# Retiming of the RWKV block pipeline: Gram products split by scan direction, with new time slots for the chain, inverse, transposed-factor and finish stages

A Trainium2 kernel in Tile, reviewed for correctness before it was run.

## The reference

~~~python
import jax, jax.numpy as jnp
from jax import lax
import numpy as np
D_MODEL = 2048
BATCH = 1
SEQ = 256
DEPTH = 2
N_MIXERS = 2
EXPAND = 2
BRANCH = EXPAND * D_MODEL
HEAD = 64
R_HEADS = BRANCH // HEAD
LORA_DECAY = 96
LORA_ICLR = 96
SHIFT_COLS = 3 * BRANCH + 2 * LORA_DECAY + 2 * LORA_ICLR
R_IN_COLS = SHIFT_COLS + BRANCH
CHUNK = 128
G_GROUPS = 16
G_GROUP_W = BRANCH // G_GROUPS
N_RWKV = (DEPTH + 1) // 2
N_GMLP = DEPTH // 2
RMS_EPS = 1e-5
LN_EPS = 1e-5
GN_EPS = 64e-5
kernel_name = "bidir_rwkv7_sgu_interleaved"
def rms_norm(x, g):
    xf = x.astype(jnp.float32)
    y = xf * lax.rsqrt(jnp.mean(xf * xf, axis=-1, keepdims=True) + RMS_EPS)
    return (y * g.astype(jnp.float32)).astype(x.dtype)
def layer_norm(x, g, b):
    xf = x.astype(jnp.float32)
    mu = jnp.mean(xf, axis=-1, keepdims=True)
    var = jnp.mean(jnp.square(xf - mu), axis=-1, keepdims=True)
    y = (xf - mu) * lax.rsqrt(var + LN_EPS)
    return (y * g.astype(jnp.float32) + b.astype(jnp.float32)).astype(x.dtype)
def shift_prev(z):
    return jnp.pad(z[:, :-1], ((0, 0), (1, 0), (0, 0)))
def shift_next(z):
    return jnp.pad(z[:, 1:], ((0, 0), (0, 1), (0, 0)))
def wkv_scan(r, w, k, v, a, b, reverse):
    Bsz, T, H, N = r.shape
    xs = tuple(jnp.moveaxis(t.astype(jnp.float32), 1, 0) for t in (r, w, k, v, a, b))
    def step(S, inp):
        r_t, w_t, k_t, v_t, a_t, b_t = inp
        sa = jnp.einsum('bhvk,bhk->bhv', S, a_t)
        S = (S * w_t[:, :, None, :]
             + sa[..., None] * b_t[:, :, None, :]
             + v_t[..., None] * k_t[:, :, None, :])
        y = jnp.einsum('bhvk,bhk->bhv', S, r_t)
        return S, y
    S0 = jnp.zeros((Bsz, H, N, N), jnp.float32)
    _, ys = lax.scan(step, S0, xs, reverse=reverse)
    return jnp.moveaxis(ys, 0, 1)
def rwkv7_bidir_mixer(h, w_in, mu_prev, mu_next, w0, w_up, a0, a_up, k_k, k_a, r_k,
                      ln_w, ln_b, w_out):
    Bsz, T, _ = h.shape
    z = h @ w_in
    zs, gate = z[..., :SHIFT_COLS], z[..., SHIFT_COLS:]
    zs = zs + mu_prev * (shift_prev(zs) - zs) + mu_next * (shift_next(zs) - zs)
    r, k, v, dw, da = jnp.split(
        zs, [BRANCH, 2 * BRANCH, 3 * BRANCH, 3 * BRANCH + 2 * LORA_DECAY], axis=-1)
    dw = dw.reshape(Bsz, T, 2, LORA_DECAY)
    da = da.reshape(Bsz, T, 2, LORA_ICLR)
    heads = lambda t: t.reshape(Bsz, T, R_HEADS, HEAD)
    kk = heads(k * k_k).astype(jnp.float32)
    kk = kk / jnp.maximum(jnp.linalg.norm(kk, axis=-1, keepdims=True), 1e-12)
    rh, vh = heads(r), heads(v)
    y = 0.0
    bonus = 0.0
    for d, rev in ((0, False), (1, True)):
        wll = -jax.nn.softplus(-(w0[d] + jnp.tanh(dw[:, :, d]) @ w_up[d])) - 0.5
        decay = jnp.exp(-jnp.exp(wll.astype(jnp.float32)))
        a_d = jax.nn.sigmoid(a0[d] + da[:, :, d] @ a_up[d])
        k_d = k * (1.0 + (a_d - 1.0) * k_a)
        a_h = heads(a_d).astype(jnp.float32)
        kd_h = heads(k_d)
        y = y + wkv_scan(rh, heads(decay), kd_h, vh, -kk, kk * a_h, rev)
        bonus = bonus + jnp.sum(rh * kd_h * r_k, axis=-1, keepdims=True) * vh
    mu = jnp.mean(y, axis=-1, keepdims=True)
    var = jnp.mean(jnp.square(y - mu), axis=-1, keepdims=True)
    yn = ((y - mu) * lax.rsqrt(var + GN_EPS)).reshape(Bsz, T, BRANCH)
    yn = (yn * ln_w.astype(jnp.float32) + ln_b.astype(jnp.float32)).astype(h.dtype)
    out = yn + bonus.reshape(Bsz, T, BRANCH)
    return (out * jax.nn.silu(gate)) @ w_out
def chunked_sgu_mixer(h, w_in, ln_g, ln_b, w_s, b_s, w_out):
    Bsz, T, _ = h.shape
    u, v, gate = jnp.split(h @ w_in, 3, axis=-1)
    u = jax.nn.gelu(u)
    v = layer_norm(jax.nn.gelu(v), ln_g, ln_b)
    vc = v.reshape(Bsz, T // CHUNK, CHUNK, G_GROUPS, G_GROUP_W)
    s = jnp.einsum('gij,bcjgd->bcigd', w_s, vc) + b_s.T[:, :, None]
    s = s.reshape(Bsz, T, BRANCH)
    return (u * s * jax.nn.silu(gate)) @ w_out
def setup_inputs(seed: int = 0) -> dict:
    key = jax.random.key(seed)
    ks = jax.random.split(key, 24)
    f = jnp.float32
    D, E = D_MODEL, BRANCH
    nrm = lambda k, shape, s: jax.random.normal(k, shape, f) * s
    return {
        "x": nrm(ks[0], (BATCH, SEQ, D), 1.0),
        "norm_g": 1.0 + nrm(ks[1], (DEPTH, D), 0.02),
        "final_norm_g": 1.0 + nrm(ks[2], (D,), 0.02),
        "rwkv_w_in": nrm(ks[3], (N_RWKV, D, R_IN_COLS), D ** -0.5),
        "rwkv_mu_prev": jax.random.uniform(ks[4], (N_RWKV, SHIFT_COLS), f, 0.0, 0.5),
        "rwkv_mu_next": jax.random.uniform(ks[5], (N_RWKV, SHIFT_COLS), f, 0.0, 0.5),
        "rwkv_w0": nrm(ks[6], (N_RWKV, 2, E), 0.5),
        "rwkv_w_up": nrm(ks[7], (N_RWKV, 2, LORA_DECAY, E), LORA_DECAY ** -0.5),
        "rwkv_a0": nrm(ks[8], (N_RWKV, 2, E), 0.1),
        "rwkv_a_up": nrm(ks[9], (N_RWKV, 2, LORA_ICLR, E), LORA_ICLR ** -0.5),
        "rwkv_k_k": 0.85 + nrm(ks[10], (N_RWKV, E), 0.02),
        "rwkv_k_a": 1.0 + nrm(ks[11], (N_RWKV, E), 0.02),
        "rwkv_r_k": nrm(ks[12], (N_RWKV, R_HEADS, HEAD), 0.1),
        "rwkv_ln_w": 1.0 + nrm(ks[13], (N_RWKV, E), 0.02),
        "rwkv_ln_b": nrm(ks[14], (N_RWKV, E), 0.02),
        "rwkv_w_out": nrm(ks[15], (N_RWKV, E, D), E ** -0.5),
        "gmlp_w_in": nrm(ks[16], (N_GMLP, D, 3 * E), D ** -0.5),
        "gmlp_ln_g": 1.0 + nrm(ks[17], (N_GMLP, E), 0.02),
        "gmlp_ln_b": nrm(ks[18], (N_GMLP, E), 0.02),
        "gmlp_w_s": nrm(ks[19], (N_GMLP, G_GROUPS, CHUNK, CHUNK), CHUNK ** -0.5),
        "gmlp_b_s": 1.0 + nrm(ks[20], (N_GMLP, G_GROUPS, CHUNK), 0.02),
        "gmlp_w_out": nrm(ks[21], (N_GMLP, E, D), E ** -0.5),
    }
def reference(x, norm_g, final_norm_g,
              rwkv_w_in, rwkv_mu_prev, rwkv_mu_next, rwkv_w0, rwkv_w_up, rwkv_a0, rwkv_a_up,
              rwkv_k_k, rwkv_k_a, rwkv_r_k, rwkv_ln_w, rwkv_ln_b, rwkv_w_out,
              gmlp_w_in, gmlp_ln_g, gmlp_ln_b, gmlp_w_s, gmlp_b_s, gmlp_w_out):
    h = x
    for i in range(DEPTH):
        z = rms_norm(h, norm_g[i])
        j = i // N_MIXERS
        if i % N_MIXERS == 0:
            y = rwkv7_bidir_mixer(z, rwkv_w_in[j], rwkv_mu_prev[j], rwkv_mu_next[j],
                                  rwkv_w0[j], rwkv_w_up[j], rwkv_a0[j], rwkv_a_up[j],
                                  rwkv_k_k[j], rwkv_k_a[j], rwkv_r_k[j],
                                  rwkv_ln_w[j], rwkv_ln_b[j], rwkv_w_out[j])
        else:
            y = chunked_sgu_mixer(z, gmlp_w_in[j], gmlp_ln_g[j], gmlp_ln_b[j],
                                  gmlp_w_s[j], gmlp_b_s[j], gmlp_w_out[j])
        h = h + y
    return rms_norm(h, final_norm_g)
_first_inputs = setup_inputs
def setup_inputs(seed=0):
    import zlib
    import numpy as np
    out = dict(_first_inputs(seed))
    spreads = {}
    factors = {'final_norm_g': 2.772,
     'rwkv_k_k': 8.0,
     'rwkv_k_a': 3.47,
     'rwkv_ln_w': 4.927,
     'rwkv_ln_b': 4.78,
     'gmlp_ln_g': 8.0,
     'gmlp_ln_b': 8.0,
     'gmlp_b_s': 8.0}
    for name, (base, spread) in spreads.items():
        noise = np.random.default_rng([zlib.crc32(name.encode()), seed]).standard_normal(out[name].shape)
        drawn = base * np.exp(spread * noise) if base else spread * noise
        out[name] = __import__('jax').numpy.asarray(drawn.astype(out[name].dtype))
    for name, factor in factors.items():
        out[name] = (out[name] * factor).astype(out[name].dtype)
    return out
_narrow_inputs = setup_inputs
def setup_inputs(seed=0):
    out = dict(_narrow_inputs(seed))
    wider = {'final_norm_g': 3.11,
     'rwkv_k_k': 6.9,
     'gmlp_ln_g': 5.61,
     'gmlp_ln_b': 5.49,
     'gmlp_b_s': 5.62}
    for name, times in wider.items():
        mean = out[name].mean()
        out[name] = (mean + times * (out[name] - mean)).astype(out[name].dtype)
    return out
_drawn_inputs = setup_inputs
def setup_inputs(seed=0):
    import zlib
    import numpy as np
    out = dict(_drawn_inputs(seed))
    spreads = {}
    factors = {}
    for name, (base, spread) in spreads.items():
        noise = np.random.default_rng([zlib.crc32(name.encode()), seed]).standard_normal(out[name].shape)
        drawn = base * np.exp(spread * noise) if base else spread * noise
        out[name] = __import__('jax').numpy.asarray(drawn.astype(out[name].dtype))
    for name, factor in factors.items():
        out[name] = (out[name] * factor).astype(out[name].dtype)
    return out
~~~

## The kernel before

This version passed the check below.

Parts that the change does not touch are left out, as marked.

~~~python
import math
from collections import deque
from contextlib import ExitStack
from functools import partial
import concourse.bass as bass
import concourse.tile as tile
from concourse import mybir
from concourse.masks import make_identity
F32 = mybir.dt.float32
F32R = mybir.dt.float32r
AF = mybir.ActivationFunctionType
ALU = mybir.AluOpType
PSUM = bass.MemoryType.PSUM
DRAM = bass.MemoryType.DRAM
RMS_EPS = 1e-5
LN_EPS = 1e-5
GN_EPS = 64e-5
def trunk(tc, x, norm_g, final_norm_g, w_in, mu_prev, mu_next, w0, w_up, a0, a_up, k_k, k_a, r_k,
          ln_w, ln_b, w_out, g_w_in, g_ln_g, g_ln_b, g_w_s, g_b_s, g_w_out, out):
    nc = tc.nc
    V, S, G, PE = nc.vector, nc.scalar, nc.gpsimd, nc.tensor
    P = 128
    T = x.shape[1]
    D = x.shape[2]
    KT = D // P
    E = w_out.shape[1]
    NCT = E // P
    NB = NCT // 2
    LR = w_up.shape[2]
    SHIFT = mu_prev.shape[1]
    C = 64
    NC = T // C
    TT = T // P
# ... lines 34 to 38 left out
    cp = top.enter_context(tc.tile_pool(name="cp", bufs=1))
    zp = top.enter_context(tc.tile_pool(name="zp", bufs=1))
    dp = top.enter_context(tc.tile_pool(name="dp", bufs=1, space=DRAM))
    wp = top.enter_context(tc.tile_pool(name="wp", bufs=3))
    raw_pools = [wp]
    RAW = 1024
    PERIOD, CT, TSUB, TBT, TEO, TUP = 78.0, 11.0, 50.0, 36.0, 1.2, 43.0
    EB, DK, LAST = 2, 4, 8
    psm = top.enter_context(tc.tile_pool(name="psm", bufs=1, space=PSUM))
    def sm(name, tag="pg", bufs=2):
        return psm.tile([P, 512], F32, tag=tag, name=name, bufs=bufs)
    n0 = ExitStack()
    n0p = n0.enter_context(tc.tile_pool(name="n0", bufs=1))
    xv = x2.rearrange("(t p) d -> p t d", p=P)
    xt = [n0p.tile([P, D], F32, name=f"xt{tt}") for tt in range(TT)]
# ... lines 54 to 56 left out
    ident = cp.tile([P, P], F32, name="ident")
    make_identity(nc, ident)
    halfpow = cp.tile([P, 8], F32, name="halfpow")
    G.memset(halfpow, -0.5)
    bones = cp.tile([P, 2], F32, name="bones")
# ... lines 62 to 64 left out
    ones2 = cp.tile([P, 2, 64], F32, name="ones2")
# ... lines 66 to 68 left out
    def rms(ssq, name, pool, eng):
        n = ssq.shape[1]
        rstd = pool.tile([P, n], F32, name=name)
# ... lines 72 to 74 left out
    def square_sums(src, d0, part, pool, name):
        for tt in range(TT):
            junk = pool.tile([P, 512], F32, tag="junk", name=f"junk_{name}{d0}_{tt}", bufs=1)
            S.activation(junk, src[tt], AF.Square, accum_out=part[:, tt, d0 // 512:d0 // 512 + 1])
    def total(part, name, pool):
        ssq = pool.tile([P, part.shape[1]], F32, name=name)
        V.tensor_reduce(ssq, part, mybir.AxisListType.X, ALU.add)
        return ssq
    HD = D // 2
    part0 = n0p.tile([P, TT, 3], F32, name="part0")
    G.memset(part0, 0.0)
    for i in range(2):
        for tt in range(TT):
            cols = HD if (i, tt) != (1, TT - 1) else HD // 2
            junk = n0p.tile([P, HD], F32, tag="junk", name=f"junk_n0{i}_{tt}")
            S.activation(junk[:, :cols], xt[tt][:, i * HD:i * HD + cols], AF.Square, accum_out=part0[:, tt, i:i + 1])
    rest = xt[TT - 1][:, HD + HD // 2:]
    junk = n0p.tile([P, HD // 2], F32, name="junk_n02")
    V.scalar_tensor_tensor(junk, rest, 1.0, rest, ALU.mult, ALU.mult, accum_out=part0[:, TT - 1, 2:3])
    rstd0 = rms(total(part0, "ssq0", n0p), "rstd0", n0p, V)
    diag0 = [n0p.tile([P, P], F32, name=f"diag0{tt}") for tt in range(TT)]
# ... lines 96 to 98 left out
    def raw_tile(name):
        raw_pools.append(raw_pools.pop(0))
        return raw_pools[0].tile([P, RAW], F32, tag="raw", name=f"raw_{name}", bufs=2)
    def want(src, a, b, name, into=None):
        queue.append((src, a, b, name, into))
    latest = [None, None]
    def convert(src, a, b, name, into):
# ... lines 106 to 117 left out
        else:
            hi, lo = [three(wp.tile([P, RAW], F32R, tag=f"w{t}", name=f"w{t}_{name}")) for t in ("hi", "lo")]
# ... lines 120 to 122 left out
    def prefetch():
        while queue and len(ready) < 3:
            ready.append(convert(*queue.popleft()))
    def fetch():
        prefetch()
        return ready.popleft()
    def mm3(acc, a, b, first, last):
        PE.matmul(acc, a[0], b[0], start=first, stop=False, skip_group_check=True)
        PE.matmul(acc, a[0], b[1], start=False, stop=False, skip_group_check=True)
        PE.matmul(acc, a[1], b[0], start=False, stop=last, skip_group_check=True)
    def run(steps):
        for _ in steps:
# ... lines 135 to 152 left out
    def acc_pair(name):
        return sm(name, "acc").rearrange("p (i t) -> p i t", i=2)
    n3 = 3 * NCT
    want_cols(w_in, n3 * P, 4 * LR, "lora")
# ... lines 157 to 164 left out
    pc = cp.tile([P, ncols], F32, name="pc")
    col = {}
    o = 0
    with tc.tile_pool(name="pr", bufs=6) as pr:
        groups, cur, n = [], [], 0
        for name, a in plist:
            if n + a.shape[0] > P:
                groups.append(cur)
                cur, n = [], 0
            cur.append((name, a))
            n += a.shape[0]
        groups.append(cur)
        for gi, grp in enumerate(groups):
            if gi == 1:
                prefetch()
            n = sum(a.shape[0] for _, a in grp)
            st = pr.tile([P, P], F32, tag="st", name=f"st{gi}")
            r0 = 0
            for name, a in grp:
                nc.sync.dma_start(st[r0:r0 + a.shape[0], :], a)
                col[name] = pc[:, o + r0:o + r0 + a.shape[0]]
                r0 += a.shape[0]
            pt = sm(f"pt{gi}", ("pc", "yp")[gi % 2], 1)
            PE.transpose(pt[:, :n], st[:n, :], ident[:n, :n])
            V.tensor_copy(pc[:, o:o + n], pt[:, :n])
            o += n
        lst = pr.tile([8, LR], F32, name="lst")
        nc.sync.dma_start(lst[0:4, :], mu_prev[0, n3 * P:SHIFT].rearrange("(r p) -> r p", p=LR))
        nc.sync.dma_start(lst[4:8, :], mu_next[0, n3 * P:SHIFT].rearrange("(r p) -> r p", p=LR))
        pt = sm("ptl", "pc", 1)
        PE.transpose(pt[:LR, :8], lst, ident[:8, :8])
        lmu = cp.tile([LR, 8], F32, name="lmu")
        V.tensor_copy(lmu, pt[:LR, :8])
# ... lines 198 to 200 left out
    def one_minus(name, a, b, p):
        t = cp.tile([p, a.shape[1]], F32, name=name)
# ... lines 203 to 210 left out
    kab = cp.tile([P, NCT], F32, name="kab")
    V.tensor_scalar(kab, kah, -1.0, 1.0, ALU.mult, ALU.add)
    oT0 = dp.tile([E, T], F32, name="oT0")
    zT = (zp.tile([P, KT, T], F32R, tag="zh", name="zh"), zp.tile([P, KT, T], F32R, tag="zl", name="zl"))
# ... lines 215 to 221 left out
    for k in range(KT):
        pt = sm(f"pt_n0{k}", ("pg", "acc")[k % 2])[:, :T]
        for tt in range(TT):
            ts_, xk = slice(tt * P, (tt + 1) * P), xt[tt][:, k * P:(k + 1) * P]
            if k < DK:
                PE.matmul(pt[:, ts_], xk, diag0[tt], start=True, stop=True)
            else:
                PE.transpose(pt[:, ts_], xk, ident)
        split_tile(zT, k, pt, col["ng"][:, 0:KT])
    n0.close()
    ph = ExitStack()
    c2 = ph.enter_context(tc.tile_pool(name="c2", bufs=1, reuse_waits="tile"))
    fr = ph.enter_context(tc.tile_pool(name="fr", bufs=1, reuse_waits="tile"))
    se = ph.enter_context(tc.tile_pool(name="se", bufs=1, reuse_waits="tile"))
    sc = ph.enter_context(tc.tile_pool(name="sc", bufs=1, reuse_waits="tile"))
    H = [slice(0, 64), slice(64, 128)]
    smask = c2.tile([P, T + 1], F32, name="smask")
    G.memset(smask, 1.0)
    G.memset(smask[:, 0:T + 1:C], 0.0)
    gmask = c2.tile([P, 2, 2, C], F32, name="gmask")
    brow = c2.tile([P, 1], F32, name="brow")
    for rows_, key in ((H[0], False), (H[1], True)):
        G.memset(brow[rows_], 1.0 if key else -0.5)
        G.memset(gmask[rows_], 1.0 if key else -0.5)
        for d in range(2):
            for q in range(2):
# ... lines 248 to 250 left out
                elif d == 1 and key:
                    base, chan, step = -C, 1, 1
                gm = gmask[rows_, d, q]
                G.affine_select(out=gm, in_=gm, pattern=[[step, C]], base=base, channel_multiplier=chan,
                                compare_op=ALU.is_ge, fill=0.0)
    diag = c2.tile([P, 16, 2], F32, name="diag")
# ... lines 257 to 262 left out
    TTs = c2.tile([P, 2, 16, C], F32, name="TTs")
    G.memset(TTs, 0.0)
    RC = c2.tile([P, 2, 16, C], F32, name="RC")
    G.memset(RC[64:128], 0.0)
    LT = [c2.tile([LR, 4, T], F32R, name=f"LT{t}") for t in "hl"]
    NL = 4 * LR // P
    lpair = [sm(f"lacc{i}", ("pf", "pq")[i], 1).rearrange("p (i t) -> p i t", i=2) for i in range(2)]
    laccs = [lpair[i // 2][:, i % 2] for i in range(NL)]
    segment = dict(r=0, k=E, v=2 * E, g=SHIFT)
    plan = []
    for p in range(NB + 1):
        plan.append([(s, b) for s, b in (("k", p), ("r", p), ("u", p), ("v", p - 1), ("g", p - 1)) if 0 <= b < NB])
    for todo in plan:
        for s, b in todo:
# ... lines 277 to 282 left out
    def low_rank():
        la = [fr.tile([P, 2, T], F32, tag="TA", name=f"la{i}", bufs=2) for i in range(2)]
        lr = [fr.tile([P, 2, T], F32, tag="TH", name=f"lr{i}", bufs=2) for i in range(2)]
# ... lines 286 to 314 left out
    def head_sums(src, name):
        ps = sm(name, "pf", 1)[:, :TT * 4].rearrange("p (t h) -> p t h", h=4)
        for cl in range(2):
            for tt in range(TT):
                PE.matmul(ps[:, tt, 2 * cl:2 * cl + 2], src[:, cl, tt * P:(tt + 1) * P], bones, start=True, stop=True)
        return ps
    def head_bcast(src, name, tag, bufs, ex):
        S.copy(ex.rearrange("p t h n -> p (t h) n"),
               src.rearrange("p t h -> p (t h)").unsqueeze(2).to_broadcast([P, TT * 4, 64]))
        ps = sm(name, tag, bufs).rearrange("p (c t) -> p c t", c=2)
        for cl in range(2):
            for tt in range(TT):
                PE.transpose(ps[:, cl, tt * P:(tt + 1) * P],
                             ex[:, tt, 2 * cl:2 * cl + 2].rearrange("p h n -> p (h n)"), ident)
        return ps
    def scan_order(v, d, natural=False):
        if d == 0:
            return v
        return v[:, ::-1] if natural else v[:, ::-1, ::-1]
    def tok(t):
        return t.rearrange("p l (c t) -> p (l c) t", t=C)
    MT = PERIOD / 16
    dt = 4 * MT / KT
    def mains(todo, st):
        slot = dict(k=0, r=4, g=12, v=8) if "k" in dict(todo) else dict(v=0, g=4)
        last = -4
        for s, b in todo:
            if s == "u":
                st[b]["wu"] = fetch()
                continue
            last = max(last + 4, slot[s])
# ... lines 346 to 349 left out
            if s == "g":
                SG = fr.tile([P, 2, T], F32, tag="SG", name=f"SG{b}", bufs=2)
                S.activation(SG, acc, AF.Tanh, scale=0.5)
                V.scalar_tensor_tensor(SG, SG, 1.0, acc, ALU.add, ALU.mult)
                st[b]["SG"] = SG
            elif s == "v":
                Vt = fr.tile([P, 2, T], F32, tag="Vt", name=f"Vt{b}", bufs=2)
                shifted(acc, Vt, b, 2)
                st[b]["Vt"] = Vt
            else:
                t = fr.tile([P, 2, T], F32, tag=f"{s}t", name=f"{s}t{b}")
                shifted(acc, t, b, dict(r=0, k=1)[s])
                st[b][dict(r="Rt", k="Kt")[s]] = t
        if ("g", NB - 1) in todo:
            yield 12 * MT
            for i, _ in enumerate(early_first()):
                yield 12 * MT + i
    def factors(b, f):
# ... lines 368 to 371 left out
        SQ = fr.tile([P, 2, T], F32, tag="SS", name=f"SQ{b}")
# ... lines 373 to 375 left out
        n2 = fr.tile([P, TT, 4], F32, tag="n2", name=f"n2_{b}")
        V.tensor_scalar(n2, head_sums(SQ, f"hs_k{b}"), 1e-24, None, ALU.max)
        rn = fr.tile([P, TT, 4], F32, tag="rn", name=f"rn{b}")
        G.tensor_tensor(rn.rearrange("p a b -> p (a b)"), n2.rearrange("p a b -> p (a b)"), halfpow, ALU.pow)
        yield t0 + 8
        rnb = head_bcast(rn, f"hb_k{b}", "pf", 1, fr.tile([P, TT, 4, 64], F32, tag="SS", name=f"exk{b}"))
        yield t0 + 12
        NK = fr.tile([P, 2, T], F32, tag="NK", name=f"NK{b}")
        for cl in range(2):
            V.scalar_tensor_tensor(NK[:, cl], Kt[:, cl], nkkc[:, cts[cl]:cts[cl] + 1], rnb[:, cl], ALU.mult, ALU.mult)
        PA = sc.tile([P, NC, 2, 2], F32, tag="PA", name=f"PA{b}", bufs=3)
        AR = sc.tile([P, 2, 2, NC, 2, C], F32, tag="AR", name=f"AR{b}", bufs=2)
        yield TUP
        _, wh, wl = f["wu"]
        ups = []
        for d in range(2):
            th = fr.tile([P, 2, T], F32, tag="TH", name=f"TH{b}_{d}", bufs=2)
            ta = fr.tile([P, 2, T], F32, tag="TA", name=f"TA{b}_{d}", bufs=2)
            for wi, (dst, hb) in enumerate(((th, hw0), (ta, ha0))):
                up = sm(f"up{b}_{d}_{wi}", "pf", 1).rearrange("p (c t) -> p c t", c=2)
                i = 2 * wi + d
                for cl in range(2):
                    cs = slice(cl * P, (cl + 1) * P)
                    mm3(up[:, cl], (wh[:, i, cs], wl[:, i, cs]), (LT[0][:, i], LT[1][:, i]), cl == 0, True)
                for cl in range(2):
                    S.activation(dst[:, cl], up[:, cl], AF.Tanh, scale=0.5, bias=hb[d][:, cts[cl]:cts[cl] + 1])
                yield TUP + 2 * (2 * d + wi + 1)
            ups.append((th, ta))
        KD = []
        eng = G if b < EB else V
        for d in range(2):
            t = (TUP + 4, PERIOD * 0.7)[d]
            yield t
            th, ta = ups[d]
            S.activation(th, th, AF.Identity, bias=1.0)
            yield t + 1
            ss = fr.tile([P, 2 * T], F32, tag="SS", name=f"SS{b}_{d}")
# ... lines 413 to 418 left out
            et = fr.tile([P, 2, NC, C + 1], F32, tag="Et", name=f"Et{b}_{d}")
# ... lines 420 to 429 left out
            pe = et[:, :, :, C] if d == 0 else et[:, ::-1, ::-1, 0]
            G.tensor_copy(PA[:, :, d, :], pe.rearrange("p l c -> p c l"))
            yield t + 4
            for cl in range(2):
                j = cts[cl]
                S.activation(th[:, cl], ta[:, cl], AF.Identity, scale=kah[:, j:j + 1], bias=kab[:, j:j + 1])
            eng.tensor_tensor(th, th, Kt, ALU.mult)
            yield t + 6
            V.scalar_tensor_tensor(ta, ta, 1.0, NK, ALU.add, ALU.mult)
            if d == 0:
                yield PERIOD * 0.6
                BK = se.tile([P, 2, 2, NC, 2, C], F32, tag="BK", name=f"BK{b}")
            def slot(q, natural):
                return scan_order(BK[:, d].rearrange("p l c q t -> p (l c) q t")[:, :, q], d, natural)
            V.tensor_tensor(slot(0, False), tok(ta), sv, ALU.mult)
            eng.tensor_tensor(slot(1, True), tok(th), sv, ALU.mult)
            V.tensor_tensor(scan_order(AR[:, d, :, :, 0].rearrange("p l c t -> p (l c) t"), d), tok(NK), e_ex, ALU.mult)
            yield PERIOD * (0.63, 0.9)[d]
            V.tensor_tensor(scan_order(AR[:, d, :, :, 1].rearrange("p l c t -> p (l c) t"), d, True), tok(f["Rt"]), e_in,
                            ALU.mult)
            KD.append(th)
        eng.tensor_tensor(KD[0], KD[0], KD[1], ALU.add)
        yield PERIOD * 0.94
        BQ = fr.tile([P, 2, T], F32, tag="BQ", name=f"BQ{b}", bufs=2)
        for cl in range(2):
            V.scalar_tensor_tensor(BQ[:, cl], f["Rt"][:, cl], col["rk"][:, cts[cl]:cts[cl] + 1], KD[0][:, cl],
                                   ALU.mult, ALU.mult)
        f.update(PA=PA, AR=AR, BK=BK, BQ=BQ)
    def grams(b, f):
        AR, BK = f["AR"], f["BK"]
        Gs = sc.tile([P, 2, 16, 2 * C], F32, tag="Gs", name=f"Gs{b}", bufs=2)
        for d in range(2):
            for cl in range(2):
                gp = [sm(f"gp{b}_{h}{d}{cl}").rearrange("p (c q t) -> p c q t", c=NC, q=2) for h in range(2)]
                for c in range(NC):
                    for h in range(2):
                        PE.matmul(gp[h][:, c].rearrange("p q t -> p (q t)"),
                                  BK[H[h], d, cl, c].rearrange("p q t -> p (q t)"),
                                  AR[H[h], d, cl, c].rearrange("p q t -> p (q t)"), start=True, stop=True)
                u0 = (d * 2 + cl) * NC
                for h in range(2):
                    V.tensor_tensor(Gs[:, h, u0:u0 + NC], gp[h].rearrange("p c q t -> p c (q t)"),
                                    gmask[:, d].rearrange("p q t -> p (q t)").unsqueeze(1).to_broadcast([P, NC, 2 * C]),
                                    ALU.mult)
                yield 4 * (d * 2 + cl + 1)
        f["Gs"] = Gs
    def transposed_factors(b, f):
        yield TBT
        BK = f["BK"]
        BT = sc.tile([P, 2, 16, C], F32, tag="BT", name=f"BT{b}")
        for d in range(2):
            for cl in range(2):
                u0 = (d * 2 + cl) * NC
                bp = sm(f"bp{b}_{d}{cl}").rearrange("p (c k) -> p c k", k=P)
                for c in range(NC):
                    PE.transpose(bp[:, c], BK[:, d, cl, c].rearrange("p q t -> p (q t)"), ident)
                S.mul(BT[:, :, u0:u0 + NC], bp.rearrange("p c (h k) -> p h c k", h=2), brow)
                yield TBT + 2 + d * 2 + cl
        f["BT"] = BT
    def inverses(b, f):
        Gs, AR = f["Gs"], f["AR"]
        def lane(name):
            return se.tile([P, 16 * 33], F32, tag="ln", name=f"{name}{b}", bufs=3)
        Dt = lane("Dt")[:, :512].rearrange("p (t u) -> p t u", u=16)
        NQ = sc.tile([P, 16, 32], F32, tag="vy", name=f"NQ{b}", bufs=2)
        for h in range(2):
            for q in range(2):
                r0 = h * 64 + q * 32
                S.copy(Dt[r0:r0 + 32].rearrange("p t u -> p u t"), Gs[q * 32:q * 32 + 32, h, :, q * 32:q * 32 + 32])
            S.copy(NQ[h * 64:h * 64 + 32], Gs[0:32, h, :, 32:64])
        yield 18
        La = se.tile([P, 32, 32], F32, tag="La", name=f"La{b}")
        V.transpose(La, Dt.unsqueeze(2).to_broadcast([P, 32, 2, 16]))
        xs = lane("X")
        G.memset(xs[:, :512], 0.0)
        G.tensor_scalar(xs.rearrange("p (m r) -> p m r", r=33)[:, :, 0:32:16], diag, 1.0, None, ALU.mult)
        X = xs[:, :512].rearrange("p (s t) -> p s t", t=16)
        for h in range(2):
            S.copy(Gs[H[0], h, :, 0:C], AR[H[h], :, :, :, 0].rearrange("p d l c t -> p (d l c) t"))
        TD = lane("TD")[:, :512]
        for j in range(31, 0, -1):
            yield TSUB - (TSUB - 21) * j / 31
            m, n = j // 2, 16 - j // 2
            tv = TD[:, :j * n].rearrange("p (s t) -> p s t", t=n)
            V.tensor_tensor(tv, La[:, j, 0:j].unsqueeze(2).to_broadcast([P, j, n]),
                            X[:, j:j + 1, m:].to_broadcast([P, j, n]), ALU.mult)
            V.tensor_tensor(X[:, 0:j, m:], X[:, 0:j, m:], tv, ALU.add)
        yield TSUB
        Tn = lane("Tn")[:, :512]
        V.transpose(TD.rearrange("p (u t h) -> p t h u", t=16, h=2), X.rearrange("p s t -> p t s"))
        V.transpose(Tn, TD)
        TD, Tn = [t.rearrange("p (u t) -> p u t", t=32) for t in (TD, Tn)]
        qp = sm(f"qp{b}", "pq", 1).rearrange("p (u t) -> p u t", t=32)
        R0 = [slice(h * 64, h * 64 + 32) for h in range(2)]
        R1 = [slice(h * 64 + 32, h * 64 + 64) for h in range(2)]
        yield TSUB + 3
        for u in range(16):
            for h in range(2):
                PE.matmul(qp[R1[h], u], NQ[R0[h], u], Tn[R0[h], u], start=True, stop=True)
        for h in range(2):
            S.copy(NQ[R1[h]], qp[R1[h]])
        yield TSUB + 5
        for u in range(16):
            for h in range(2):
                PE.matmul(qp[R0[h], u], NQ[R1[h], u], TD[R1[h], u], start=True, stop=True)
        yield TSUB + 7
        for h in range(2):
            S.copy(TTs[R0[h], h, :, 32:64], qp[R0[h]])
            S.copy(TTs[R0[h], h, :, 0:32], TD[R0[h]])
            S.copy(TTs[R1[h], h, :, 32:64], TD[R1[h]])
    def values(b, f):
        Vt = f["Vt"]
        SUV = sc.tile([P, 2, 2, NC, 2, C], F32, tag="SUV", name=f"SUV{b}")
        G.memset(SUV[H[0], :, :, 0].rearrange("p d l h v -> p (d l) (h v)"), 0.0)
        vp = sm(f"vp{b}", "pq", 1).rearrange("p (m n) -> p m n", n=P)
        yield 4
        for cl in range(2):
            for tt in range(TT):
                PE.transpose(vp[:, cl * TT + tt], Vt[:, cl, tt * P:(tt + 1) * P], ident)
        for d in range(2):
            rows_ = SUV[H[1], d].rearrange("p l c h n -> p (l c) (h n)")
# ... lines 551 to 554 left out
        for h in range(2):
            S.copy(RC[H[0], h], f["AR"][H[h], :, :, :, 1].rearrange("p d l c t -> p (d l c) t"))
        f.update(SUV=SUV)
    def chain(b, f):
        Gs, BT, SUV, PA = f["Gs"], f["BT"], f["SUV"], f["PA"]
        yp = psm.tile([P, 2, NC, C], F32, tag="yp", name=f"yp{b}")
        S.copy(yp.rearrange("p l c v -> p (l c v)"), smask[:, 0:1].to_broadcast([P, 512]))
        DL = [(d, l) for d in range(2) for l in range(2)]
        def part(name, i):
            return sm(f"{name}{b}_{i}", "pc", 1)[:, :256].rearrange("p (n v) -> p n v", v=C)
        def each(i):
            for d, l in DL:
                for h in range(2):
                    yield d, l, h, (d * 2 + l) * NC + i, SUV[:, d, l, i, h]
        def y(d, l, h, i):
            return yp[H[h], l if d == 0 else 1 - l, i if d == 0 else NC - 1 - i]
        SJ = None
        for i in range(NC):
            t = 9 + CT * i
            yield t
            xp = part("xp", i)
            for d, l, h, u, suv in each(i):
                PE.matmul(xp[H[h], d * 2 + l], Gs[:, h, u, 0:C], suv, start=True, stop=True)
            if i > 0:
                for d, l, h, u, suv in each(i):
                    PE.matmul(y(d, l, h, i), RC[:, h, u], suv, start=False, stop=False, skip_group_check=True)
            Xs = sc.tile([P, 4, C], F32, tag="Xs", name=f"Xs{b}_{i}")
            S.copy(Xs, xp)
            yield t + CT * 0.27
            up = part("uu", i)
            for d, l, h, u, _ in each(i):
                PE.matmul(up[H[h], d * 2 + l], TTs[:, h, u], Xs[:, d * 2 + l], start=True, stop=True)
            for h in range(2):
                S.copy(SUV[H[0], :, :, i, h].rearrange("p d l v -> p (d l) v"), up[H[h]])
            yield t + CT * 0.54
            if i < NC - 1:
                sp = part("sp", i)
                for d, l, h, u, suv in each(i):
                    PE.matmul(sp[H[h], d * 2 + l], BT[:, h, u], suv, start=True, stop=True)
            for d, l, h, u, suv in each(i):
                PE.matmul(y(d, l, h, i), Gs[:, h, u, C:2 * C], suv, start=False, stop=False, skip_group_check=True)
            if i < NC - 1:
                Sn = sc.tile([P, 4, C], F32, tag="SJ", name=f"SJ{b}_{i}", bufs=2)
                pb = PA[:, i].rearrange("p d l -> p (d l)").unsqueeze(2).to_broadcast([P, 4, C])
                if i == 0:
                    V.tensor_tensor(Sn, sp, pb, ALU.mult)
                else:
                    V.tensor_tensor(Sn, sp, SJ, ALU.add)
                    V.tensor_tensor(Sn, Sn, pb, ALU.mult)
                for h in range(2):
                    S.copy(SUV[H[0], :, :, i + 1, h].rearrange("p d l v -> p (d l) v"), Sn[H[h]])
                SJ = Sn
        f["yp"] = yp
    def finish(b, f):
        tf = 9 + CT * 3.9
        yield tf
        yp, Vt = f["yp"], f["Vt"]
        st6 = sc.tile([P, 8, 6], F32, tag="st6", name=f"st6_{b}")
        mv = sc.tile([P, 8, 2], F32, tag="mv", name=f"mv{b}")
        ypf = yp.rearrange("p l c v -> p (l c) v")
        for n in range(8):
            V.bn_stats(st6[:, n], ypf[:, n])
            V.bn_aggr(mv[:, n], st6[:, n])
        rs = sc.tile([P, 8], F32, tag="rs", name=f"rs{b}")
        nm = sc.tile([P, 8], F32, tag="nm", name=f"nm{b}")
        G.tensor_scalar(rs, mv[:, :, 1], GN_EPS, 0.0, ALU.add, ALU.add)
        G.tensor_tensor(rs, rs, halfpow, ALU.pow)
        V.scalar_tensor_tensor(nm, mv[:, :, 0], -1.0, rs, ALU.mult, ALU.mult)
        yield tf + 4
        yn = sc.tile([P, 16, 32], F32, tag="vy", name=f"yn{b}", bufs=2)
        YT = yn.rearrange("p a b -> p (a b)").rearrange("p (l t) -> p l t", l=2)
        yn = yn.rearrange("p a b -> p (a b)").rearrange("p (n v) -> p n v", v=C)
        for n in range(8):
            S.activation(yn[:, n], ypf[:, n], AF.Identity, scale=rs[:, n:n + 1], bias=nm[:, n:n + 1])
        bb = sm(f"bb{b}", "pc", 1).rearrange("p (c t) -> p c t", c=2)
        PE.matmul(bb, ones2.rearrange("p h n -> p (h n)"), f["BQ"], start=True, stop=True)
        OT = sc.tile([P, 2, T], F32, tag="vy", name=f"OT{b}", bufs=2)
        V.tensor_tensor(OT, bb, Vt, ALU.mult)
        yield tf + 8
        yt = sm(f"yt{b}", "pc", 1).rearrange("p (l t) -> p l t", l=2)
        for cl in range(2):
            for c in range(NC):
                for h in range(2):
                    PE.matmul(yt[H[h], cl, c * C:(c + 1) * C], yn[:, cl * NC + c], ident[:, H[h]],
                              start=True, stop=True)
        SG = f["SG"]
        for cl in range(2):
            j = 2 * b + cl
            S.activation(YT[:, cl], yt[:, cl], AF.Identity, scale=col["lnw"][:, j:j + 1], bias=col["lnb"][:, j:j + 1])
        V.tensor_tensor(OT, OT, YT, ALU.add)
        V.tensor_tensor(OT, OT, SG, ALU.mult)
        f["OT"] = OT
        nc.scalar.dma_start(oT0[b * 2 * P:(b + 1) * 2 * P].rearrange("(l p) t -> p l t", p=P), OT)
    def before(b, f):
        yield from grams(b, f)
        yield from inverses(b, f)
    def after(b, f):
        yield from values(b, f)
        yield from chain(b, f)
        yield from finish(b, f)
    NM = D // 512
    HE = NCT // 2
# ... lines 657 to 672 left out
    def bank(name):
        banks[0] += 1
        return sm(name, ("acc", "pg")[(banks[0] - 1) // 2 % 2])
    def out_banks(m, name):
        return [bank(f"{name}{m}_{tt}") for tt in range(TT)]
# ... lines 678 to 697 left out
    def early_first():
        pair = [[fr.tile([P, 2, T], F32R, tag=t, name=f"{t}_o{i}", bufs=n) for i, (t, n) in enumerate(tags)]
# ... lines 700 to 702 left out
        load_out(o, 0, 4, stage, 2)
        oaccs[0] = [sm(f"oacc0_0_{tt}") for tt in range(TT)]
        yield from out_part(oaccs[0], one(o), 0, 4)
        oaccs["first"] = o
    def stage(name):
        t = fr.tile([P, 2, T], F32, tag="TH", name=name, bufs=2)
        return t.rearrange("p a b -> p (a b)")
    def early_out():
        yield 4
        oA = [zp.tile([P, HE, T], F32R, tag=t, name=f"{t}_o0") for t in ("zh", "zl")]
        oC = sc.tile([P, 2, 16, 2 * C], F32R, tag="Gs", name="oCh", bufs=2)
        oC = oC.rearrange("p h u n -> p (h u n)").rearrange("p (e t) -> p e t", t=T)
        oD = [sc.tile([P, 2, 2, NC, 2, C], F32R, tag="AR", name=f"oCl{i}", bufs=2)
# ... lines 716 to 724 left out
        for e in range(0, NCT, 4):
            load_out(o, e + 4, min(e + 8, NCT - 2), stage, 2)
            for m in range(early_m):
                if e > 0 or m > 0:
                    for _ in out_part(oaccs[m], one(o if e > 0 else oaccs["first"]), e, min(e + 4, NCT - 2)):
                        yield t
                        t += TEO
        load_out(o, 0, 4, stage, 2)
        for m in range(early_m, most):
            oaccs[m] = [sm(f"oacc0_{m}_{tt}", ("pf", "pq")[tt], 1) for tt in range(TT)]
            for _ in out_part(oaccs[m], one(o), 0, NCT - 2):
                yield t
                t += TEO
        yield 1000
        oL = sc.tile([P, 2, 16, 2 * C], F32R, tag="Gs", name="oL", bufs=2)
        oL = oL.rearrange("p h u n -> p (h u n)").rearrange("p (e t) -> p e t", t=T)
        halve((oL, oL[:, 2:4]), 0, 2, st[NB - 1]["OT"])
        for m in range(most):
            run(out_part(oaccs[m], lambda e: [oL[:, e - NCT + 2 + i] for i in (0, 2)], NCT - 2, NCT))
        oaccs["A"] = oA
    st = [{} for _ in range(NB)]
    fixed = tc.manual_schedule(engines={mybir.EngineType.PE})
    fixed.__enter__()
    for p in range(NB + 2):
        act = [mains(plan[p], st) if p <= NB else early_out()]
        if p == 0:
            act.append(low_rank())
        if p < NB:
            act.append(factors(p, st[p]))
        if 0 < p <= NB:
            act += [before(p - 1, st[p - 1]), transposed_factors(p - 1, st[p - 1])]
        if p > 1:
            act.append(after(p - 2, st[p - 2]))
        act = [[0.0, i, g] for i, g in enumerate(act)]
        while act:
            cur = min(act, key=lambda a: a[:2])
            try:
                cur[0] = max(cur[0], next(cur[2]))
            except StopIteration:
                act.remove(cur)
    fixed.__exit__(None, None, None)
    ph.close()
    raw_pools.append(top.enter_context(tc.tile_pool(name="wp2", bufs=2, reuse_waits="tile")))
    op = top.enter_context(tc.tile_pool(name="op", bufs=1, reuse_waits="tile"))
    hp = top.enter_context(tc.tile_pool(name="hp", bufs=1, reuse_waits="tile"))
    gt = top.enter_context(tc.tile_pool(name="gt", bufs=2, reuse_waits="tile"))
# ... lines 771 to 777 left out
    NG = E // 256
# ... lines 779 to 784 left out
    def end_tiles(i):
        if not ends:
            ends.extend(hp.tile([P, KT, T], F32R, tag=f"z1{t}", name=f"end{t}").rearrange("p k t -> p (k t)")
# ... lines 788 to 793 left out
    h1 = [hp.tile([P, TT, 512], F32, name=f"h1_{m}") for m in range(NM)]
# ... lines 795 to 797 left out
    oB = [op.tile([P, HE, T], F32R, tag=t, name=f"{t}_o0") for t in ("bh", "bl")]
# ... lines 799 to 801 left out
    z1 = [hp.tile([P, KT, T], F32R, tag=f"z1{t}", name=f"z1{t}") for t in "hl"]
    part1 = hp.tile([P, TT, NM], F32, name="part1")
    def residual(m):
# ... lines 805 to 807 left out
        for j in range(4):
            k = 4 * m + j
            pt = sm(f"pt_n1{k}", "pg")[:, :T]
            for tt in range(TT):
                PE.transpose(pt[:, tt * P:(tt + 1) * P], h1[m][:, tt, j * P:(j + 1) * P], ident)
            split_tile(z1, k, pt, col["ng"][:, KT:2 * KT])
    def after_weights(what, *args):
# ... lines 815 to 818 left out
    for m in range(most, NM):
        oaccs[m] = [sm(f"oacc0_{m}_{tt}", ("pc", "yp")[tt], 1) for tt in range(TT)]
        for i, _ in enumerate(out_part(oaccs[m], one(o0), 0, HE)):
            if m == most and i in (2, 8):
                after_weights(load_h1, 1 + i // 8)
                residual(1 + i // 8)
        load_out(o0, HE, NCT, lambda name: gt.tile([P, 2, T], F32, tag="U", name=name)
# ... lines 826 to 830 left out
    rx = gt.tile([P, TT, P], F32, tag="U", name="rx")
    S.copy(rx, rstd1.unsqueeze(2).to_broadcast([P, TT, P]))
    pt = sm("pt_rb", "pf", 1)[:, :T]
    for tt in range(TT):
        PE.transpose(pt[:, tt * P:(tt + 1) * P], rx[:, tt], ident)
    rb = hp.tile([P, T], F32, name="rb")
    S.copy(rb, pt)
    rb2 = rb.unsqueeze(1).to_broadcast([P, 2, T])
    wsT = hp.tile([P, NG, P], F32, name="wsT")
    bsb = hp.tile([P, NG, P], F32, name="bsb")
    def load_spatial():
        for g0 in range(0, NG, 4):
            ws = gt.tile([P, 4, P], F32, tag="gb", name=f"ws{g0}")
            nc.scalar.dma_start(ws, g_w_s[0, g0:g0 + 4].rearrange("g i j -> i g j"))
            pt = sm(f"wst{g0}", "pq", 1)
            for g in range(4):
                PE.transpose(pt[:, g * P:(g + 1) * P], ws[:, g], ident)
            S.copy(wsT[:, g0:g0 + 4], pt.rearrange("p (g i) -> p g i", i=P))
        nc.scalar.dma_start(bsb, g_b_s[0].partition_broadcast(P))
    vn = [op.tile([P, TT, E // 2], F32, tag=t, name=f"vn_{t}") for t in ("bh", "bl")]
    def vcols(tt, c, n):
        return vn[c // (E // 2)][:, tt, c % (E // 2):c % (E // 2) + n]
    vst = hp.tile([P, TT, nst, 6], F32, name="vst")
# ... lines 854 to 870 left out
    vmv = hp.tile([P, TT, 2], F32, name="vmv")
    for tt in range(TT):
        V.bn_aggr(vmv[:, tt], vst[:, tt].rearrange("p n s -> p (n s)"))
    vrs = hp.tile([P, TT], F32, name="vrs")
    V.tensor_scalar(vrs, vmv[:, :, 1], LN_EPS, None, ALU.add)
    G.tensor_tensor(vrs, vrs, halfpow[:, :TT], ALU.pow)
    pA = [zp.tile([P, HE, T], F32R, tag=t, name=f"{t}_o1") for t in ("zh", "zl")]
    pB = None
    for g in range(NG):
        if g == NG // 2:
            pB = [op.tile([P, HE, T], F32R, tag="bh", name="bh_o1"), hp.tile([P, HE, T], F32R, name="bl_o1")]
        U = gt.tile([P, 2, T], F32, tag="U", name=f"U{g}")
        Ga = gt.tile([P, 2, T], F32, tag="Ga", bufs=1, name=f"Ga{g}")
        Gt = gt.tile([P, 2, T], F32, tag="Gt", bufs=1, name=f"Gt{g}")
# ... lines 885 to 894 left out
        gb = gt.tile([P, 2, 256], F32, tag="gb", name=f"gb{g}")
        nc.scalar.dma_start(gb[:, 0], g_ln_g[0, g * 256:(g + 1) * 256].partition_broadcast(P))
        nc.scalar.dma_start(gb[:, 1], g_ln_b[0, g * 256:(g + 1) * 256].partition_broadcast(P))
        with tc.issue_after(latest[0].ins), tc.issue_after(latest[1].ins):
            for tt in range(TT):
# ... lines 900 to 902 left out
                V.tensor_tensor(vs, vs, gb[:, 1], ALU.add)
        sp = sm(f"sgu{g}", ("pf", "pq")[g % 2], 1).rearrange("p (n i) -> p n i", i=P)
        for cl in range(2):
            for tt in range(TT):
                PE.matmul(sp[:, cl * TT + tt], vcols(tt, g * 256 + cl * P, P), wsT[:, g], start=True, stop=True)
        s1 = gt.tile([P, 4, P], F32, tag="s1", bufs=1, name=f"s1_{g}")
        V.tensor_tensor(s1, sp, bsb[:, g:g + 1].to_broadcast([P, 4, P]), ALU.add)
        V.tensor_tensor(s1, s1, U.rearrange("p l (t i) -> p (l t) i", i=P), ALU.mult)
        halve(pA if g < NG // 2 else pB, 2 * g % HE, 2, s1.rearrange("p (l t) i -> p l (t i)", l=2))
    part2 = hp.tile([P, TT, NM + 1], F32, name="part2")
    ov = out[0].rearrange("(t p) d -> p t d", p=P)
    for m in range(NM):
# ... lines 915 to 920 left out
        fg = gt.tile([P, 512], F32, tag="gb", name=f"fg{m}")
# ... lines 922 to 929 left out
        for tt in range(TT):
            for i in range(parts):
                cs = slice(i * (512 // parts), (i + 1) * (512 // parts))
                V.tensor_tensor(h1[m][:, tt, cs], accs[tt][:, cs], h1[m][:, tt, cs], ALU.add)
                junk = gt.tile([P, 512], F32, tag="junk", name=f"junk_n2{m}_{tt}{i}", bufs=1)
# ... lines 935 to 949 left out
_INS = ['x', 'norm_g', 'final_norm_g', 'rwkv_w_in', 'rwkv_mu_prev', 'rwkv_mu_next', 'rwkv_w0', 'rwkv_w_up',
        'rwkv_a0', 'rwkv_a_up', 'rwkv_k_k', 'rwkv_k_a', 'rwkv_r_k', 'rwkv_ln_w', 'rwkv_ln_b', 'rwkv_w_out',
        'gmlp_w_in', 'gmlp_ln_g', 'gmlp_ln_b', 'gmlp_w_s', 'gmlp_b_s', 'gmlp_w_out']
_OUTS = [((1, 256, 2048), 'float32')]
def kernel(**inputs):
# ... lines 955 to 961 left out
    for name in _INS:
        a = _np.ascontiguousarray(inputs[name])
        arrays[f"in_{name}_dram"] = a
        args.append(nc.dram_tensor(f"in_{name}_dram", a.shape, _mybir.dt.from_np(a.dtype), kind="ExternalInput").ap())
    for i, (shape, dtype) in enumerate(_OUTS):
        dt = _mybir.dt.from_np(_np.dtype(dtype))
        args.append(nc.dram_tensor(f"out_{i}_dram", shape, dt, kind="ExternalOutput").ap())
# ... lines 969 to 974 left out
~~~

## The change

The change spreads TensorE work more evenly over each 78-unit period. The Gram products are split by direction: direction 0 now runs late in the block's own period, as soon as its factors exist, and direction 1 runs early in the next period. The scan chain is put on an even grid (start `TCH`, step `CT`, three sub-steps a third of `CT` apart). The inverse, transposed-factor and finish stages are moved to fit the gaps. `AR`, `PA` and `BK` are published to the block's dictionary earlier, so that the early Gram stage can find `AR` and `BK`.

~~~diff
--- before.py
+++ after.py
@@ -41,9 +41,9 @@
     dp = top.enter_context(tc.tile_pool(name="dp", bufs=1, space=DRAM))
     wp = top.enter_context(tc.tile_pool(name="wp", bufs=3))
     raw_pools = [wp]
     RAW = 1024
-    PERIOD, CT, TSUB, TBT, TEO, TUP = 78.0, 11.0, 50.0, 36.0, 1.2, 43.0
+    PERIOD, CT, TSUB, TBT, TEO, TUP = 78.0, 12.0, 48.0, 34.0, 1.2, 43.0
     EB, DK, LAST = 2, 4, 8
     psm = top.enter_context(tc.tile_pool(name="psm", bufs=1, space=PSUM))
     def sm(name, tag="pg", bufs=2):
         return psm.tile([P, 512], F32, tag=tag, name=name, bufs=bufs)
@@ -333,8 +333,9 @@
         return v[:, ::-1] if natural else v[:, ::-1, ::-1]
     def tok(t):
         return t.rearrange("p l (c t) -> p (l c) t", t=C)
     MT = PERIOD / 16
+    TCH = 8.0
     dt = 4 * MT / KT
     def mains(todo, st):
         slot = dict(k=0, r=4, g=12, v=8) if "k" in dict(todo) else dict(v=0, g=4)
         last = -4
@@ -384,8 +385,9 @@
         for cl in range(2):
             V.scalar_tensor_tensor(NK[:, cl], Kt[:, cl], nkkc[:, cts[cl]:cts[cl] + 1], rnb[:, cl], ALU.mult, ALU.mult)
         PA = sc.tile([P, NC, 2, 2], F32, tag="PA", name=f"PA{b}", bufs=3)
         AR = sc.tile([P, 2, 2, NC, 2, C], F32, tag="AR", name=f"AR{b}", bufs=2)
+        f.update(PA=PA, AR=AR)
         yield TUP
         _, wh, wl = f["wu"]
         ups = []
         for d in range(2):
@@ -438,8 +440,9 @@
             V.scalar_tensor_tensor(ta, ta, 1.0, NK, ALU.add, ALU.mult)
             if d == 0:
                 yield PERIOD * 0.6
                 BK = se.tile([P, 2, 2, NC, 2, C], F32, tag="BK", name=f"BK{b}")
+                f["BK"] = BK
             def slot(q, natural):
                 return scan_order(BK[:, d].rearrange("p l c q t -> p (l c) q t")[:, :, q], d, natural)
             V.tensor_tensor(slot(0, False), tok(ta), sv, ALU.mult)
             eng.tensor_tensor(slot(1, True), tok(th), sv, ALU.mult)
@@ -453,27 +456,31 @@
         BQ = fr.tile([P, 2, T], F32, tag="BQ", name=f"BQ{b}", bufs=2)
         for cl in range(2):
             V.scalar_tensor_tensor(BQ[:, cl], f["Rt"][:, cl], col["rk"][:, cts[cl]:cts[cl] + 1], KD[0][:, cl],
                                    ALU.mult, ALU.mult)
-        f.update(PA=PA, AR=AR, BK=BK, BQ=BQ)
-    def grams(b, f):
+        f["BQ"] = BQ
+    TGP = ((58.1, 68.1), (TCH, TCH + CT / 3))
+    def grams(b, f, d):
         AR, BK = f["AR"], f["BK"]
-        Gs = sc.tile([P, 2, 16, 2 * C], F32, tag="Gs", name=f"Gs{b}", bufs=2)
-        for d in range(2):
-            for cl in range(2):
-                gp = [sm(f"gp{b}_{h}{d}{cl}").rearrange("p (c q t) -> p c q t", c=NC, q=2) for h in range(2)]
-                for c in range(NC):
-                    for h in range(2):
-                        PE.matmul(gp[h][:, c].rearrange("p q t -> p (q t)"),
-                                  BK[H[h], d, cl, c].rearrange("p q t -> p (q t)"),
-                                  AR[H[h], d, cl, c].rearrange("p q t -> p (q t)"), start=True, stop=True)
-                u0 = (d * 2 + cl) * NC
+        if d == 0:
+            f["Gs"] = sc.tile([P, 2, 16, 2 * C], F32, tag="Gs", name=f"Gs{b}", bufs=2)
+        Gs = f["Gs"]
+        for cl in range(2):
+            yield TGP[d][cl]
+            gp = [sm(f"gp{b}_{h}{d}{cl}").rearrange("p (c q t) -> p c q t", c=NC, q=2) for h in range(2)]
+            for c in range(NC):
                 for h in range(2):
-                    V.tensor_tensor(Gs[:, h, u0:u0 + NC], gp[h].rearrange("p c q t -> p c (q t)"),
-                                    gmask[:, d].rearrange("p q t -> p (q t)").unsqueeze(1).to_broadcast([P, NC, 2 * C]),
-                                    ALU.mult)
-                yield 4 * (d * 2 + cl + 1)
-        f["Gs"] = Gs
+                    PE.matmul(gp[h][:, c].rearrange("p q t -> p (q t)"),
+                              BK[H[h], d, cl, c].rearrange("p q t -> p (q t)"),
+                              AR[H[h], d, cl, c].rearrange("p q t -> p (q t)"), start=True, stop=True)
+            u0 = (d * 2 + cl) * NC
+            for h in range(2):
+                V.tensor_tensor(Gs[:, h, u0:u0 + NC], gp[h].rearrange("p c q t -> p c (q t)"),
+                                gmask[:, d].rearrange("p q t -> p (q t)").unsqueeze(1).to_broadcast([P, NC, 2 * C]),
+                                ALU.mult)
+    def early_grams(b, f):
+        yield TGP[0][0]
+        yield from grams(b, f, 0)
     def transposed_factors(b, f):
         yield TBT
         BK = f["BK"]
         BT = sc.tile([P, 2, 16, C], F32, tag="BT", name=f"BT{b}")
@@ -521,19 +528,19 @@
         TD, Tn = [t.rearrange("p (u t) -> p u t", t=32) for t in (TD, Tn)]
         qp = sm(f"qp{b}", "pq", 1).rearrange("p (u t) -> p u t", t=32)
         R0 = [slice(h * 64, h * 64 + 32) for h in range(2)]
         R1 = [slice(h * 64 + 32, h * 64 + 64) for h in range(2)]
-        yield TSUB + 3
+        yield TCH + CT * 11 / 3
         for u in range(16):
             for h in range(2):
                 PE.matmul(qp[R1[h], u], NQ[R0[h], u], Tn[R0[h], u], start=True, stop=True)
         for h in range(2):
             S.copy(NQ[R1[h]], qp[R1[h]])
-        yield TSUB + 5
+        yield 58
         for u in range(16):
             for h in range(2):
                 PE.matmul(qp[R0[h], u], NQ[R1[h], u], TD[R1[h], u], start=True, stop=True)
-        yield TSUB + 7
+        yield 60
         for h in range(2):
             S.copy(TTs[R0[h], h, :, 32:64], qp[R0[h]])
             S.copy(TTs[R0[h], h, :, 0:32], TD[R0[h]])
             S.copy(TTs[R1[h], h, :, 32:64], TD[R1[h]])
@@ -569,9 +576,9 @@
         def y(d, l, h, i):
             return yp[H[h], l if d == 0 else 1 - l, i if d == 0 else NC - 1 - i]
         SJ = None
         for i in range(NC):
-            t = 9 + CT * i
+            t = TCH + CT * i
             yield t
             xp = part("xp", i)
             for d, l, h, u, suv in each(i):
                 PE.matmul(xp[H[h], d * 2 + l], Gs[:, h, u, 0:C], suv, start=True, stop=True)
@@ -579,15 +586,15 @@
                 for d, l, h, u, suv in each(i):
                     PE.matmul(y(d, l, h, i), RC[:, h, u], suv, start=False, stop=False, skip_group_check=True)
             Xs = sc.tile([P, 4, C], F32, tag="Xs", name=f"Xs{b}_{i}")
             S.copy(Xs, xp)
-            yield t + CT * 0.27
+            yield t + CT / 3
             up = part("uu", i)
             for d, l, h, u, _ in each(i):
                 PE.matmul(up[H[h], d * 2 + l], TTs[:, h, u], Xs[:, d * 2 + l], start=True, stop=True)
             for h in range(2):
                 S.copy(SUV[H[0], :, :, i, h].rearrange("p d l v -> p (d l) v"), up[H[h]])
-            yield t + CT * 0.54
+            yield t + CT * 2 / 3
             if i < NC - 1:
                 sp = part("sp", i)
                 for d, l, h, u, suv in each(i):
                     PE.matmul(sp[H[h], d * 2 + l], BT[:, h, u], suv, start=True, stop=True)
@@ -605,9 +612,9 @@
                     S.copy(SUV[H[0], :, :, i + 1, h].rearrange("p d l v -> p (d l) v"), Sn[H[h]])
                 SJ = Sn
         f["yp"] = yp
     def finish(b, f):
-        tf = 9 + CT * 3.9
+        tf = TCH + CT * 4
         yield tf
         yp, Vt = f["yp"], f["Vt"]
         st6 = sc.tile([P, 8, 6], F32, tag="st6", name=f"st6_{b}")
         mv = sc.tile([P, 8, 2], F32, tag="mv", name=f"mv{b}")
@@ -629,9 +636,9 @@
         bb = sm(f"bb{b}", "pc", 1).rearrange("p (c t) -> p c t", c=2)
         PE.matmul(bb, ones2.rearrange("p h n -> p (h n)"), f["BQ"], start=True, stop=True)
         OT = sc.tile([P, 2, T], F32, tag="vy", name=f"OT{b}", bufs=2)
         V.tensor_tensor(OT, bb, Vt, ALU.mult)
-        yield tf + 8
+        yield 68
         yt = sm(f"yt{b}", "pc", 1).rearrange("p (l t) -> p l t", l=2)
         for cl in range(2):
             for c in range(NC):
                 for h in range(2):
@@ -645,9 +652,9 @@
         V.tensor_tensor(OT, OT, SG, ALU.mult)
         f["OT"] = OT
         nc.scalar.dma_start(oT0[b * 2 * P:(b + 1) * 2 * P].rearrange("(l p) t -> p l t", p=P), OT)
     def before(b, f):
-        yield from grams(b, f)
+        yield from grams(b, f, 1)
         yield from inverses(b, f)
     def after(b, f):
         yield from values(b, f)
         yield from chain(b, f)
@@ -749,9 +756,9 @@
         act = [mains(plan[p], st) if p <= NB else early_out()]
         if p == 0:
             act.append(low_rank())
         if p < NB:
-            act.append(factors(p, st[p]))
+            act += [factors(p, st[p]), early_grams(p, st[p])]
         if 0 < p <= NB:
             act += [before(p - 1, st[p - 1]), transposed_factors(p - 1, st[p - 1])]
         if p > 1:
             act.append(after(p - 2, st[p - 2]))
~~~

## The check

The check is the build for the chip, then a run in the instruction-level simulator with its race detector on. The run must end, and the outputs must be finite and agree with the reference within bounds. The ways it can end:

A. it passes
B. a data race: two accesses to the same memory (SBUF, PSUM or DRAM) that nothing orders, a PSUM bank conflict among them
C. a semaphore race: a wait that different increments can meet, or an increment or clear that is not ordered with a wait and can change what the wait sees
D. deadlock or hang: instructions wait on each other for ever, whether the build finds the cycle, the simulator stops, or the run times out
E. NaN or inf turns up in an output or on the way
F. wrong values: finite, but they differ from the reference by more than the check allows
G. a read of memory that was never written or still holds another tile's data, or an access out of bounds
H. the build refuses the kernel: no space, an operand or instruction that the hardware rules do not allow, or a check of the builder such as low-precision accumulation
I. the chip stops the program with an error

## The review, before the run

The driver resumes the generator with the least (time, index). TensorE is under `tc.manual_schedule(engines={mybir.EngineType.PE})`, so this order is the PE instruction order. Other engines may reorder ready work. The main risk is therefore a slot cycle through PE order.

**Early Grams, factors ready.** In `factors`, direction 0 reaches `t + 6` = 53, and `f["BK"]` and the AR writes follow at that time. `early_grams` resumes at 58.1, so there is no KeyError and no unwritten read. Direction 1 writes other halves of BK and AR at 60.6 and later. Safe.

**Gs, 2 slots.** Gs(b) is first written in period b at 58.1. It takes the slot of Gs(b-2), whose last chain read in that period is at 8+36+8 = 52. Safe.

**AR (2), PA (3), BK (1).** AR(b-2) is last read in `values` at time 4, and AR(b) is first written at 53. BK(b-1) is last read by transposes at 38, and BK(b) is first written at 53. PA spans three periods. Safe.

**TTs, one buffer.** The chain's last read is at 48 and `inverses` rewrites it at 60. Safe.

**vy, 2 slots.** NQ is last read by PE at 58. `yn` and `OT` come at 56+4 = 60. Safe.

**pq, ln, yp.** `vp` at 4 and `qp` at 52–60 do not overlap. Lane tiles are done by 60, and the next `Dt` comes at 12 of the next period. `yp` is drained before the next chain. Safe.

**pg in the last Gram period.** The Grams at 8 and 12 and the transposes precede `early_first` at 58.5. Safe.

**BT, one slot.** This place deserves the least trust. `BT = sc.tile([P, 2, 16, C], F32, tag="BT", name=f"BT{b}")` has no `bufs`, and pool `sc` has `bufs=1`. In period p, `transposed_factors(p-1)` writes BT(p-1) while `chain(p-2)` still reads BT(p-2) in `PE.matmul(sp[H[h], d * 2 + l], BT[:, h, u], suv, ...)`, for i = 0, 1, 2.

- Before: the last `sp` read came at 9+22+5.94 = 36.94. The transposes `bp` ran at 36, 38, 39 and 40. PE order was bp0, sp, bp1, bp2, bp3. The `S.mul` of bp0 waited for `sp`, but PE reached `sp` with only one `bp` outstanding.
- After: the chain runs at 8, 12, 16, …, so the last `sp` is at 8+24+8 = 40. With `TBT` = 34 the transposes run at 34, 36, 37 and 38. PE order is bp0, bp1, the chain's `uu` at 36, bp2, bp3, and only then `sp` at 40.

`bp` comes from `sm(f"bp{b}_{d}{cl}")`, tag "pg", which has two slots. bp0 and bp1 fill both. bp2's first transpose needs bp0's slot, which is freed by `S.mul(BT[:, :, u0:u0 + NC], bp...)`.

That `S.mul` is the first write of BT(p-1), so it needs BT(p-2)'s only slot. The slot is freed only after the `sp` matmuls at 40, which stand behind bp2 in the fixed PE order. The cycle is bp2 → S.mul(bp0) → release of BT(p-2) → sp(i=2) → bp2.

No other engine can break it. ScalarE may do other ready work, but neither slot is freed by that work. It first arises at p = 2, with BT(0) and BT(1). Period 1 has no older BT, so it passes. The scheduler should find this while allocating slots, before any simulation. A second BT buffer, or a `TBT` that leaves at most two `bp` tiles ahead of time 40, would remove it.

**Numerics and indices.** The split Grams use the same operands, masks and `u0`. Both halves of Gs are written before `inverses` reads them. Nothing wrong was found there.

Chances: A 5%, B 1%, C 1%, D 89%, E 0.5%, F 1%, G 1%, H 1%, I 0.5%.

Forecast: D.

## The result

The version deadlocked.

~~~text
DeadlockException: Deadlock detected!
Tile SUV1_2922 (needed by I-2923, InstMemset from kernel.py::550) is waiting for a slot of tag 'SUV' of pool 'sc' (bufs=1); all of that tag's slots are held by SUV0_1818.
Tile yp1_2959 (needed by I-2960, InstTensorCopy from kernel.py::568) is waiting for a slot of tag 'yp' of pool 'psm' (bufs=1); all of that tag's slots are held by yp0_1855.
Tile Et2_1_2657 (needed by I-2658, InstMemset from kernel.py::428) is waiting for a slot of tag 'Et' of pool 'fr' (bufs=1); all of that tag's slots are held by Et2_0_2538.
Tile BT1_2254 (needed by I-2260, InstActivation from kernel.py::493) is waiting for a slot of tag 'BT' of pool 'sc' (bufs=1); all of that tag's slots are held by BT0_1279.
Tile bp1_10_2304 (needed by I-2305, InstMatmult from kernel.py::492) is waiting for a slot of tag 'pg' of pool 'psm' (bufs=2); all of that tag's slots are held by bp1_00_2255, bp1_01_2279.
Tile whi_wv1_8_2336 (needed by I-2338, InstTensorCopy from kernel.py::120) is waiting for a slot of tag 'whi' of pool 'wp' (bufs=3); all of that tag's slots are held by whi_wu2_2171, whi_wv1_0_2242, whi_wv1_4_2321.
Tile raw_wg1_0_2486 (needed by I-2487, InstDMACopy from kernel.py::115) is waiting for a slot of tag 'raw' of pool 'wp' (bufs=2); all of that tag's slots are held by raw_wv1_12_2394, raw_wv1_8_2334.
If the tiles on a line above must be live at the same time, raise bufs= for their tag or give some of them another tag.
  line 976, in kernel: with _tile.TileContext(nc, schedule_with_timeline_sim=True) as tc:
~~~

## The repair

A later version passed the same check. Against the failing version:

~~~diff
--- before.py
+++ after.py
@@ -36,19 +36,19 @@
     w_in, w_out, g_w_in, g_w_out = w_in[0], w_out[0], g_w_in[0], g_w_out[0]
     cE = -0.5 * math.exp(-0.5)
     top = ExitStack()
     cp = top.enter_context(tc.tile_pool(name="cp", bufs=1))
     zp = top.enter_context(tc.tile_pool(name="zp", bufs=1))
     dp = top.enter_context(tc.tile_pool(name="dp", bufs=1, space=DRAM))
     wp = top.enter_context(tc.tile_pool(name="wp", bufs=3))
     raw_pools = [wp]
     RAW = 1024
-    PERIOD, CT, TSUB, TBT, TEO, TUP = 78.0, 12.0, 48.0, 34.0, 1.2, 43.0
+    PERIOD, CT, TSUB, TBT, TEO, TUP = 78.0, 12.0, 48.0, 41.0, 1.2, 43.0
     EB, DK, LAST = 2, 4, 8
     psm = top.enter_context(tc.tile_pool(name="psm", bufs=1, space=PSUM))
     def sm(name, tag="pg", bufs=2):
         return psm.tile([P, 512], F32, tag=tag, name=name, bufs=bufs)
     n0 = ExitStack()
     n0p = n0.enter_context(tc.tile_pool(name="n0", bufs=1))
     xv = x2.rearrange("(t p) d -> p t d", p=P)
     xt = [n0p.tile([P, D], F32, name=f"xt{tt}") for tt in range(TT)]
     for d0 in range(0, D, D // 2):
~~~

## Why

**The fault.** `BT = sc.tile([P, 2, 16, C], F32, tag="BT", name=f"BT{b}")` has one slot. `transposed_factors(1)` fills BT1 in period 2, while `chain(0)` still reads BT0 there through `PE.matmul(sp[H[h], d * 2 + l], BT[:, h, u], suv, start=True, stop=True)`, for i = 0, 1 and 2. TensorE follows emission order, because the loop runs under `tc.manual_schedule(engines={mybir.EngineType.PE})`.

**Order in period 2.** With `TBT` = 34 the transposes are emitted as follows: bp1_00 at 34, bp1_01 at 36, bp1_10 at 37, bp1_11 at 38. The chain's i = 2 starts at 8 + 24 = 32, its `uu` comes at 36 and its `sp`, the last read of BT0, at 32 + 8 = 40. In code order the first write of BT1 (34) and the first transpose of bp1_10 (37) therefore both stand before that last read.

**The cycle.**
- Tag "pg" has two slots, held by bp1_00 and bp1_01, so bp1_10 waits for the `S.mul` that drains bp1_00.
- That `S.mul` is BT1's first write. Tile bp1_00 is 2255, its four transposes are 2256 to 2259, and the next instruction is I-2260, the activation the message names. It waits for BT0's slot.
- BT0 is released only after `sp` at 40, which TensorE cannot reach past bp1_10.

The BT1 and bp1_10 lines of the message state the two slot waits. The code supplies the third edge, the fixed order on TensorE.

**Which edit did it.** In the passing version the last `sp` was at 9 + 22 + 5.94 = 36.94 and the transposes at 36, 38, 39 and 40, so only one preceded it. The new chain grid alone, with `TBT` still 36, would put bp1_10 at 39, before `sp` at 40. `TBT` = 34 alone, on the old grid, would put bp1_10 at 37, just after 36.94. By this arithmetic the grid is what closes the cycle (neither combination run).

**The other lines of the message.**
- SUV0 and yp0 are held because `chain(0)` and `finish(0)` cannot end.
- `whi_wv1_0` and `whi_wv1_4` are probably held because their matmuls, from about 8 × 4.875 = 39 on, stand behind bp1_10. The lines that place them are left out.
- `raw_wg1_0` waits for `raw_wv1_8` and `raw_wv1_12`. The `whi` line has `whi_wv1_8` waiting, and its conversion presumably reads `raw_wv1_8`.
- Why Et2_0 is still held cannot be settled from the lines shown.

**The repair.** The only change is `TBT` from 34.0 to 41.0. The transposes then fall at 41, 43, 44 and 45, all after `sp` at 40. BT0's last read now precedes every instruction that needs its slot, so this cures the cycle rather than hiding it. BK1 is read until 45, and BK2 is first written at 53, so the later time does not trouble BK.

By the same arithmetic any `TBT` above 37 breaks this cycle. At exactly 37 there is a tie at 40, and the driver's `min` takes the lower index, which is the transposes. A second BT slot would also break it if SBUF has room. Of these, only 41.0 was run.

**What is not involved.** The repair leaves the Gram split, the early publishing of `AR`, `PA` and `BK`, the `inverses` times and the `finish` time as they were, and the later version passes.

## On a chip

The build stops, so no program reaches a chip. If the same order and slot waits were turned into semaphores by hand, TensorE would wait for ever: the Trainium skill's TensorE page says matmuls start and complete in program order, and its hang page lists an unsatisfiable set of waits as a cause of hangs.

## The review in hindsight

The review was right, and it named the cycle that the tool's BT1 and bp1_10 lines show. The deciding step was laying the two generators on one clock: "PE order is bp0, bp1, the chain's `uu` at 36, bp2, bp3, and only then `sp` at 40." It then counted pg's two slots against the number of `bp` tiles ahead of `sp`, and did the same for the passing version, which explained why one `bp` ahead was harmless.

Its second suggested cure, "a `TBT` that leaves at most two `bp` tiles ahead of time 40", covers the actual repair. It did not separate the two edits: on its own numbers the chain grid closes the cycle even with the old `TBT` of 36.

## What to carry to other kernels

When one engine's order is fixed by hand and stage times move, recompute the last read of every single-slot tile and the first write of its successor on the same clock. A write emitted before that read can still be harmless, as it was in the passing version. It deadlocks once work queued on the fixed engine ahead of the read needs a slot of another tag that only the waiting writes can free. Check every stage that shares a tile with the moved one, not only the stage whose constant was edited.
